# A change to a kernel

A Trainium2 kernel in raw Bass. Each change is traced through the code before it is run; then its result is given, and at the end why.

## The inputs

From the reference program:

~~~python
D_MODEL = 1024
BATCH = 1
SEQ = 1024
DEPTH = 2
DEC_BATCH = 8
DEC_SEQ = 4
PAST_LEN = 2048
PAGE_SIZE = 128
D_MIX = D_MODEL
H_A = 4
W_A = (3 * D_MIX) // 8
DV_A = W_A // H_A
DK_A = DV_A // 2
CHUNK_A = 128
POOL_WINDOWS = (2, 4, 8, 16)
G_B = 4
W_B = D_MIX // 4
CG_B = W_B // G_B
POOL_HIST = 15
DH_C = 64
W_C = D_MIX - W_A - W_B
H_C = W_C // DH_C
Q_BLOCK = 128
D_FF = 4 * D_MODEL
EPS = 1e-6
FGATE_BIAS_C = 3.0
IN_SIZES = (H_A * DK_A, H_A * DK_A, W_A, H_A, H_A, W_A, W_B, W_C, W_C, W_C, H_C)
N_IN = H_A * DK_A * 2 + W_A * 2 + H_A * 2 + W_B + W_C * 3 + H_C
kernel_name = "hymba_mlstm_pool_fox_decode_step"
_drawn_inputs = setup_inputs
def setup_inputs(seed: int = 0) -> dict:
    key = jax.random.key(seed)
    ks = jax.random.split(key, 26)
    f32 = jnp.float32
    def nrm(k, shape, s):
        return jax.random.normal(k, shape, f32) * s
    n_pages = PAST_LEN // PAGE_SIZE
    n_phys = (5 * DEC_BATCH * n_pages + 3) // 4
    page_table = jax.random.permutation(ks[0], n_phys)[:DEC_BATCH * n_pages].reshape(DEC_BATCH, n_pages).astype(jnp.int32)
    off_fa = col_offset(4)
    off_fc = col_offset(10)
    gate_off = jnp.zeros((N_IN,), f32)
    gate_off = gate_off.at[off_fa:off_fa + H_A].set(jnp.linspace(3.0, 6.0, H_A))
    gate_off = gate_off.at[off_fc:off_fc + H_C].set(FGATE_BIAS_C)
    return {
        "x_prompt": nrm(ks[1], (BATCH, SEQ, D_MODEL), 1.0),
        "x_sample": nrm(ks[2], (DEC_BATCH, DEC_SEQ, D_MODEL), 1.0),
        "c_prompt": nrm(ks[3], (BATCH, D_MODEL), 1.0),
        "c_sample": nrm(ks[4], (DEC_BATCH, D_MODEL), 1.0),
        "cache_k": nrm(ks[5], (DEPTH, n_phys, PAGE_SIZE, H_C, DH_C), 1.0),
        "cache_v": nrm(ks[6], (DEPTH, n_phys, PAGE_SIZE, H_C, DH_C), 1.0),
        "cache_logf": jax.nn.log_sigmoid(nrm(ks[7], (DEPTH, n_phys, PAGE_SIZE, H_C), 1.0) + FGATE_BIAS_C),
        "page_table": page_table,
        "state_C": nrm(ks[8], (DEPTH, DEC_BATCH, H_A, DV_A, DK_A), 0.1),
        "state_n": nrm(ks[9], (DEPTH, DEC_BATCH, H_A, DK_A), 0.1),
        "state_m": nrm(ks[10], (DEPTH, DEC_BATCH, H_A), 0.5),
        "state_pool": nrm(ks[11], (DEPTH, DEC_BATCH, POOL_HIST, W_B), 1.0),
        "w_ada": nrm(ks[12], (DEPTH, D_MODEL, 6 * D_MODEL), 0.5 * D_MODEL ** -0.5),
        "b_ada": nrm(ks[13], (DEPTH, 6 * D_MODEL), 0.02),
        "g_norm1": 1.0 + nrm(ks[14], (DEPTH, D_MODEL), 0.05),
        "g_norm2": 1.0 + nrm(ks[15], (DEPTH, D_MODEL), 0.05),
        "w_in": nrm(ks[16], (DEPTH, D_MODEL, N_IN), D_MODEL ** -0.5),
        "b_in": nrm(ks[17], (DEPTH, N_IN), 0.02) + gate_off[None, :],
        "g_head_a": 1.0 + nrm(ks[18], (DEPTH, H_A, DV_A), 0.05),
        "w_pool": nrm(ks[19], (DEPTH, G_B, CG_B, CG_B), CG_B ** -0.5),
        "s_pool": 1.0 + nrm(ks[20], (DEPTH, W_B), 0.1),
        "w_out": nrm(ks[21], (DEPTH, D_MIX, D_MODEL), D_MIX ** -0.5),
        "w_up": nrm(ks[22], (DEPTH, D_MODEL, D_FF), D_MODEL ** -0.5),
        "w_down": nrm(ks[23], (DEPTH, D_FF, D_MODEL), D_FF ** -0.5),
        "g_final": 1.0 + nrm(ks[24], (D_MODEL,), 0.05),
    }
def setup_inputs(seed=0):
    import zlib
    import numpy as np
    out = dict(_drawn_inputs(seed))
    spreads = {}
    factors = {'cache_logf': 4.945, 'g_head_a': 8.0, 's_pool': 3.16}
    for name, (base, spread) in spreads.items():
        noise = np.random.default_rng([zlib.crc32(name.encode()), seed]).standard_normal(out[name].shape)
        drawn = base * np.exp(spread * noise) if base else spread * noise
        out[name] = __import__('jax').numpy.asarray(drawn.astype(out[name].dtype))
    for name, factor in factors.items():
        out[name] = (out[name] * factor).astype(out[name].dtype)
    return out
~~~

## The kernel

This version passes the check below. Parts that the changes do not touch are left out, as marked.

~~~python
import numpy as np
import concourse.bass as bass
from concourse import mybir
from concourse.alu_op_type import AluOpType as ALU
F32, F32R, I32, BF16 = mybir.dt.float32, mybir.dt.float32r, mybir.dt.int32, mybir.dt.bfloat16
ACT = mybir.ActivationFunctionType
AXX = mybir.AxisListType.X
P = 128
LAYERS, DM, DFF = 2, 1024, 4096
SEQ, NB, NT = 1024, 8, 4
NS = NB * NT
TOK = SEQ + NS
NCH, CW = 3, TOK // 3
KT = DM // P
# ... lines 15 to 17 left out
HC, DH = 6, 64
HIST = 15
PAGES, PG = 16, 128
# ... lines 21 to 23 left out
BIG = 1e30
QA, KA, VA, GT, OA, U, QC, KC, VC, NF = 0, 2, 4, 7, 8, 11, 13, 16, 19, 22
SH1, SC1, G1, SH2, SC2, G2 = range(0, 48, 8)
def columns(spec):
    at, out = 0, {}
# ... lines 29 to 38 left out
def trunk(nc, xT, cT, consts, suffix, params, g_final, w_first, first_params, w_ada, next_params, w_in, w_out, w_ff, state, hist, kv, lfT, pages,
          y, o_k, o_v, o_lf, o_C, o_m, o_Cs, o_ms, o_pool, o_pools, x_spill, past_sums):
    at = [nc.sbuf_base + (-nc.sbuf_base) % 64]
# ... lines 42 to 51 left out
    ROW = TOK * 4
# ... lines 53 to 65 left out
    aH = tile("aH", [P, KT, TOK], aH0, F32R)
    aL = tile("aL", [P, KT, TOK], aL0, F32R)
    F = tile("F", [P, NF, TOK], F0)
# ... lines 69 to 84 left out
    PS = nc.alloc_psum_tensor("PS", [P, 8, 512], F32)
# ... lines 86 to 114 left out
    few = tile("few", [P, KT, NS], F0 + 20 * ROW + 2048)
    plain = [tile(f"plain{s}", [P, SEQ], F0 + (8 + s) * ROW) for s in range(4)]
# ... lines 117 to 119 left out
    SUMS = ("squared", "added")
    ROOTS = ("summed", "rooted", "inverted", "spread")
    HALVES = ("chain", "few", "scaled", "modded", "high", "low")
    def norm(name, parts):
        return {n: sem(f"{name}_{n}") for n in parts}
# ... lines 125 to 128 left out
    def add_square(dve, N, j, total, parts):
# ... lines 130 to 134 left out
        nc.vector.tensor_tensor(total[:], total[:], parts[j % 2][:], ALU.add).then_inc(N["added"], 1)
    i_norm = norm("start", SUMS)
    i_in, i_x, i_con, i_cond, i_sig, i_cs = (sem(f"start_{n}") for n in ("loaded", "rows_in", "constants", "conditions", "sigmoid", "silu"))
    i_seg, i_scan, i_off, i_sum, i_out, i_suf = (sem(f"start_{n}") for n in ("segments", "scanned", "offsets", "sums", "sums_out", "suffix"))
    i_g = [sem(f"start_gathered{l}") for l in range(LAYERS)]
    a_loaded = [sem(f"start_ada{s}") for s in range(4)]
    a_done, a_taken, a_folded, a_moved, a_padded = (sem(f"start_ada_{n}") for n in ("done", "taken", "folded", "moved", "padded"))
    pages_n = lfT.shape[0] // LAYERS
    HP = HC * PG
    Glf = [tile(f"Glf{l}", [P, HC, PG], aH0 + 4 * HP * l) for l in range(LAYERS)]
    seg = tile("seg", [P, HC, PG], aH0 + 4 * HP * LAYERS)
    suf = tile("suf", [P, P], aH0 + 4 * HP * (LAYERS + 1))
    none = tile("none", [(8 - HC) * NB, PAST // 4], aH0 + 4 * HP * (LAYERS + 1) + 512)
# ... lines 148 to 170 left out
            last.then_inc(N["spread"], 1)
            pe.wait_ge(N["spread"], half + 1)
    two = lambda ap: ap.rearrange("p (g n) -> p g n", g=2)
# ... lines 174 to 191 stand in the diff
            rs_ = PS[:, 5, 480:512].rearrange("p (o n) -> p o n", o=1).to_broadcast([P, KT, NS])
            link(nc.vector.tensor_tensor(few[:], x[:, :, SEQ:TOK], rs_, ALU.mult))
            link(nc.vector.tensor_tensor(f4, f4, token(sc), ALU.mult))
# ... lines 195 to 211 stand in the diff
        def landed(n):
            return 16 * sum(spot(i) == spot(n) for i in range(landed_before, n + 1))
        def load(sp, n):
            before = max((m for m in range(n) if spot(m) == spot(n)), default=-1)
            if before >= 0:
                sp.wait_ge(s["split"], before + 1)
            sp.dma_start(raw[spot(n)][:], source(n).rearrange("a p k n -> (a p) k n")).then_inc(loaded[spot(n)], 16)
        def split_high(pool, n):
# ... lines 220 to 222 left out
            nc.gpsimd.tensor_copy(home(n)[0][:], raw[spot(n)][:]).then_inc(s["high"], 1)
        def split_low(dve, n):
            wh, wl = home(n)
            dve.wait_ge(s["high"], n + 1)
            nc.vector.tensor_tensor(wl[:], raw[spot(n)][:], wh[:].bitcast(F32), ALU.subtract).then_inc(s["split"], 1)
        return s, load, split_high, split_low
    def part_product(p, part, k, high, low, home=None):
        wh, wl = home or (whi[p], wlo[p])
        for w, a in ((wh, high), (wh, low), (wl, high)):
            last = nc.tensor.matmul(PS[:, 3 * p + part, 0:CW], w[:, k, :], a[:, k, part * CW:(part + 1) * CW],
                                    start=k == 0 and w is wh and a is high, stop=k == KT - 1 and w is wl)
        return last
    def panel(pe, s, n, high, low, beside=None, after=None):
        pe.wait_ge(s["split"], n + 1)
        for part in range(NCH):
            if n >= 2:
                pe.wait_ge(s["room"], NCH * (n - 2) + part + 1)
            for k in range(KT):
                last = part_product(n % 2, part, k, high, low)
# ... lines 242 to 246 left out
    def panel_by_tile(pe, s, n, high, low, tile_ready, beside=None, after=None):
        pe.wait_ge(s["split"], n + 1)
        if n >= 2:
            pe.wait_ge(s["room"], NCH * (n - 1))
        for k in range(KT):
            tile_ready(k)
            for part in range(NCH):
                last = part_product(n % 2, part, k, high, low)
            if k == 2 and beside:
                beside(n)
# ... lines 257 to 272 stand in the diff
        act.wait_ge(s["done"], NCH * (n + 1))
        if n >= 2:
            act.wait_ge(s["used"], n - 1)
        nc.scalar.activation(three(ev[n % 2][:]), banks(n % 2), func).then_inc(s["room"], NCH)
    def add_residual(dve, link, s, n, gate, j):
        t = ev[n % 2]
        dve.wait_ge(s["room"], NCH * (n + 1))
        if n:
            dve.wait_ge(s["used"], n)
        link(nc.vector.tensor_tensor(res[:], t[:, SEQ:TOK].rearrange("p (b t) -> p b t", b=NB), per_token(mod[:, gate, 1:9]), ALU.mult))
        xs = x[:, j, SEQ:TOK].rearrange("p (b t) -> p b t", b=NB)
        nc.vector.tensor_tensor(xs, xs, res[:], ALU.add)
# ... lines 285 to 291 stand in the diff
    TURN = [BLOCKS // 2 + i for i in range(BLOCKS // 2)] + list(range(BLOCKS // 2))
    SUMMED_AT, SPREAD_AT = 5, 6
    squared_after = {1: (0, 1, 2, 3), 2: (4, 5), 3: (6, 7)}
    OFFSETS_AT = {2: 0, 3: 1}
    with nc.Block() as block:
        @block.sync
        def _(sp):
# ... lines 299 to 303 left out
            def sums_out(l):
                sp.wait_ge(i_sum, l + 1)
                for q in range(4):
                    sp.dma_start(past_sums[l, 8 * q:8 * q + HC].rearrange("h b (n s) -> (b n) h s", s=PG), Glf[l][q::4]).then_inc(i_out, 16)
# ... lines 308 to 325 left out
            for l in range(LAYERS):
                for q in range(4):
                    sp.dma_start(past_sums[l, 8 * q + HC:8 * q + 8].rearrange("r b n -> (r b) n"), none[:]).then_inc(i_out, 16)
# ... lines 329 to 338 left out
            for l in range(LAYERS):
# ... lines 340 to 343 left out
            sp.wait_ge(i_out, 16 * 8 * LAYERS)
        @block.gpsimd
        def _(pool):
# ... lines 347 to 349 left out
            for l in range(LAYERS):
# ... lines 351 to 356 left out
        def _(act):
            act.wait_ge(i_cond, 32)
            nc.scalar.activation(sig[:], cs[:].rearrange("p a b -> p (a b)"), ACT.Sigmoid).then_inc(i_sig, 1)
            for i in range(BLOCKS):
# ... lines 361 to 363 left out
                nc.scalar.activation(first_rows[i % 2][:], PS[:, i % 2, 0:256], ACT.Copy).then_inc(a_taken, 1)
                if i == SUMMED_AT:
                    root(act, i_norm)
# ... lines 367 to 372 stand in the diff
                pe.wait_ge(a_loaded[i % 4], 16 * (i // 4) + 16)
                if i >= 2:
                    pe.wait_ge(a_taken, i - 1)
# ... lines 376 to 380 left out
            def fold(i):
# ... lines 382 to 384 left out
                if i >= 2:
                    pe.wait_ge(a_moved, i - 1)
# ... lines 387 to 395 left out
            pe.wait_ge(a_padded, 2)
            for i in range(BLOCKS):
# ... lines 398 to 404 left out
                if i == SUMMED_AT:
                    pe.wait_ge(i_norm["added"], KT - 2)
                    pe.wait_ge(i_norm["squared"], KT)
                    sum_squares(pe, i_norm, ss, sq_last[(KT - 1) % 2])
                if i == SPREAD_AT:
                    spread_roots(pe, i_norm)
            fold(BLOCKS - 1)
        @block.vector
        def _(dve):
            nc.vector.memset(cw[:], 0.0).then_inc(a_padded, 1)
# ... lines 415 to 418 left out
            dve.wait_ge(a_padded, 1)
            nc.vector.tensor_copy(cw[:, :, 0:9], cs[:]).then_inc(a_padded, 1)
# ... lines 421 to 423 left out
            for l in range(LAYERS):
                dve.wait_ge(i_g[l], 16)
                g = Glf[l][:].rearrange("p h n -> p (h n)")
                nc.vector.tensor_tensor_scan(g, seg[:].rearrange("p h n -> p (h n)"), g, 0.0, ALU.mult, ALU.add).then_inc(i_scan, 1)
            dve.wait_ge(i_con, 32)
            for i in range(BLOCKS):
# ... lines 430 to 432 left out
                nc.vector.tensor_tensor(mod[:, at:at + 2, :], PS[:, 2 + i % 2, 0:32].rearrange("p (a n) -> p a n", a=2)[:, :, 0:9], b, ALU.add)\
                    .then_inc(a_moved, 1)
                if i in OFFSETS_AT:
# ... lines 436 to 438 left out
                    nc.vector.tensor_tensor(Glf[l][:], Glf[l][:], o, ALU.add).then_inc(i_sum, 1)
                for j in squared_after.get(i + 1, ()):
                    add_square(dve, i_norm, j, ss, sq_last)
                if i == BLOCKS // 2 - 1:
                    dve.wait_ge(a_moved, BLOCKS // 2)
                    scale_and_gain(SC1, nxt[:, NEXT["g1"]]).then_inc(a_padded, 1)
# ... lines 445 to 459 stand in the diff
    def scratch(name, base):
        S = {}
        at = base
# ... lines 463 to 465 left out
        S["plain"] = ([tile(f"{name}_wide{i}", [P, 2 * CW], at + 8 * CW * i) for i in range(2)],
                      [tile(f"{name}_thin{i}", [P, CW], at + 4 * CW * i) for i in range(4)])
        at += 16 * CW
        S["few"] = tile(f"{name}_few", [P, KT, NS], at)
# ... lines 470 to 474 left out
    def phase_norm(S, N, first, dest, sc, sh):
# ... lines 476 to 480 left out
        buffer = lambda ph, k: S["plain"][ph][k % (2, 4)[ph]]
# ... lines 482 to 504 left out
        def scale(dve, ph, k):
# ... lines 506 to 509 left out
            if k >= free:
                dve.wait_ge(N["low"], i - free + 1)
            nc.vector.scalar_tensor_tensor(pairs(ph, buffer(ph, k)[:]), pairs(ph, x[:, k, COLS[ph]]), mod[:, sc + k, 0:1], spread_to(ph),
                                           ALU.mult, ALU.mult).then_inc(N["scaled"], 1)
        def high(act, ph, k):
            act.wait_ge(N["scaled"], KT * (first + ph) + k + 1)
            nc.scalar.activation(dh[:, k, prompt(ph)], buffer(ph, k)[:, 0:tokens(ph)], ACT.Identity, bias=mod[:, sh + k, 0:1]).then_inc(N["high"], 1)
        def low(dve, ph, k):
            dve.wait_ge(N["high"], KT * (first + ph) + k + 1)
            r = prompt(ph)
            nc.vector.scalar_tensor_tensor(dl[:, k, r], buffer(ph, k)[:, 0:tokens(ph)], mod[:, sh + k, 0:1], dh[:, k, r].bitcast(F32),
                                           ALU.add, ALU.subtract).then_inc(N["low"], 1)
        def samples(dve, link):
# ... lines 523 to 530 left out
            nc.vector.tensor_tensor(dl[:, :, SEQ:TOK], few_[:], dh[:, :, SEQ:TOK].bitcast(F32), ALU.subtract).then_inc(N["few"], 1)
# ... lines 532 to 542 left out
    NPAN = len(ORDER)
# ... lines 544 to 577 left out
    def projection(l):
        begun = l > 0
        s, load, split_high, split_low = stream("in", lambda n: w_in[l * NPAN + n:l * NPAN + n + 1], spot=lambda n: n % 2 if n < 6 else 0,
                                                freed=lambda n: 5 if n == 2 else NCH * (n - 1) if n >= 2 else 0, landed_before=2 if begun else 0)
        N = norm("norm1", ROOTS + HALVES)
# ... lines 583 to 589 left out
        S = {n: sem(f"unit_{n}") for n in names}
# ... lines 591 to 612 left out
        with nc.Block() as block:
            @block.sync
            def _(sp):
# ... lines 616 to 625 left out
                for n in range(2, NPAN):
                    load(sp, n)
                    if n == 2:
                        sp.wait_ge(N["low"], KT)
# ... lines 630 to 642 left out
                sp.wait_ge(S["query"], CH + 1)
                sp.wait_ge(S["scaled"], CH + 1)
# ... lines 645 to 648 left out
                                 CT[64 * e:64 * e + 64].rearrange("p (b e) n -> p b e n", e=2)[:, :, e]).then_inc(late_store, 16)
                sp.wait_ge(s["room"], NCH * 18)
                sp.dma_start(o_k[bass.ds(l, 1)].rearrange("a p b n -> (a p) b n"), F[:, KC:KC + 3, :]).then_inc(late_store, 16)
                sp.wait_ge(S["state"], CH + 1)
# ... lines 653 to 666 stand in the diff
                def mask(u):
                    ch, n = UNITS[u]
                    pool.wait_ge(S["exp"], u + 1)
                    v_ = E[u % 2][0:n, :].rearrange("p (h t) -> p h t", h=HA)[:, :, 0:n]
                    nc.gpsimd.affine_select(out=v_, in_=v_, compare_op=ALU.is_ge, fill=0.0, base=0,
                                            pattern=[[0, HA], [1, n]], channel_multiplier=-1).then_inc(S["masked"], 1)
                if begun:
                    pool.sem_inc(s["high"], 2)
                nc.gpsimd.memset(R3[:], 0.0).then_inc(zeroed, 1)
                pool.wait_ge(N["scaled"], KT)
                pool.wait_ge(N["few"], 1)
# ... lines 678 to 681 left out
                pool.wait_ge(s["high"], 3)
                pool.wait_ge(s["room"], NCH)
# ... lines 684 to 687 left out
                pool.wait_ge(s["room"], 2 * NCH)
# ... lines 689 to 694 left out
                pool.wait_ge(s["split"], 6)
# ... lines 696 to 713 left out
            def _(pe):
                def third(n, part):
                    if part == 0:
                        pe.wait_ge(s["split"], n + 1)
                    pe.wait_ge(s["room"], (NCH * (n - 1) if n > 2 else 0) + part + 1)
# ... lines 719 to 723 left out
                def turn_rows():
# ... lines 725 to 727 left out
                    pe.wait_ge(s["room"], 2 * NCH)
# ... lines 729 to 742 left out
                def begin(u):
                    ch, n = UNITS[u]
                    t0 = ch * P
                    if u == 0:
                        pe.wait_ge(s["room"], NCH * START)
# ... lines 748 to 750 left out
                    pe.wait_ge(S["query"], u + 1)
# ... lines 752 to 761 left out
                    if u >= 1:
                        pe.wait_ge(S["keys"], u)
                        pe.wait_ge(S["scaled"], u)
# ... lines 765 to 775 left out
                def finish(u):
# ... lines 777 to 780 left out
                    pe.wait_ge(S["scaled"], u + 1)
# ... lines 782 to 797 left out
                    if ch < CH:
# ... lines 799 to 801 left out
                        last.then_inc(S["update"], 1)
                    else:
# ... lines 804 to 809 left out
                        last.then_inc(S["update"], 1)
# ... lines 811 to 821 left out
                def turn_values(t):
                    n = min(P, TOK - t * P)
                    if t == 0:
                        pe.wait_ge(s["room"], NCH * NPAN)
# ... lines 826 to 852 left out
                if begun:
                    pe.wait_ge(s["split"], 2)
                    sums(pe, 1)
                    for part in range(NCH):
                        if part == NCH - 1:
                            pe.wait_ge(N["few"], 1)
                        for n in range(2):
                            for k in range(KT):
                                if part == NCH - 1 and n == 0:
                                    pe.wait_ge(N["low"], k + 1)
                                last = part_product(n, part, k, aH, aL)
                                if part == 0 and n == 0 and k == 5:
# ... lines 865 to 872 stand in the diff
                    u = n - START
                    third(n, 0)
                    conditions(3 * (n - 2))
# ... lines 876 to 896 left out
            def _(act):
                def emptied(n, part):
                    r = ORDER[n]
                    act.wait_ge(s["done"], NCH * n + part + 1)
                    nc.scalar.activation(F[:, r, part * CW:(part + 1) * CW], PS[:, part, 0:CW], ACT.Sigmoid if OA <= r < OA + 3 else ACT.Identity,
                                         scale=con[:, CONST["scale"].start + r:CONST["scale"].start + r + 1],
                                         bias=par[:, PARAM["b_in"].start + r:PARAM["b_in"].start + r + 1]).then_inc(s["room"], 1)
                def emptied_first(n):
                    r = ORDER[n]
                    act.wait_ge(s["done"], 5 + n)
                    nc.scalar.activation(three(F[:, r, :]), banks(n), ACT.Identity, scale=con[:, CONST["scale"].start + r:CONST["scale"].start + r + 1],
                                         bias=par[:, PARAM["b_in"].start + r:PARAM["b_in"].start + r + 1]).then_inc(s["room"], NCH)
# ... lines 909 to 911 left out
                def query(u):
# ... lines 913 to 920 left out
                    last.then_inc(S["query"], 1)
# ... lines 922 to 925 left out
                def value(u):
                    ch, n = UNITS[u]
                    act.wait_ge(S["values"], u + 1)
                    if u >= 2:
                        act.wait_ge(S["update"], u if u == CH else u - 1)
# ... lines 931 to 952 left out
                link = chain_on(act, logs_done)
                if begun:
                    root_part(act, 1)
# ... lines 956 to 962 stand in the diff
                emptied_first(1)
                act.wait_ge(gated, 3)
                link(nc.scalar.activation(logs[:], Z, ACT.Abs))
                link(nc.scalar.activation(logs[:], logs[:], ACT.Exp, scale=-1.0))
                link(nc.scalar.activation(logs[:], logs[:], ACT.Ln, bias=1.0))
                for n in range(2, NPAN):
# ... lines 969 to 975 left out
                    if n == 18:
                        act.wait_ge(S["update"], CH)
# ... lines 978 to 983 left out
                    if n == START - 1:
                        query(0)
                    if 0 <= u <= CH:
                        value(u)
                        decay(u)
                        if u < CH:
                            query(u + 1)
                    emptied(n, 1)
                    take_rows(3 * (n - 2) + 1)
                    if n == 6:
                        act.wait_ge(turned_rows, 1)
                        act.wait_ge(s["split"], 6)
# ... lines 996 to 1016 left out
            def _(dve):
# ... lines 1018 to 1032 left out
                def maxima():
# ... lines 1034 to 1042 left out
                    whole, high = F[0:HC, GT, 0:SEQ], forget_high[0:HC, 0:SEQ]
# ... lines 1044 to 1051 left out
                    nc.vector.tensor_tensor(w[:, SEQ:TOK].rearrange("p (b t) -> p b t", b=NB), sam(R3), end(sam(Mrow), NB, NT),
                                            ALU.subtract).then_inc(rows_done, 1)
# ... lines 1054 to 1056 left out
                    nc.vector.tensor_tensor(sam(arow), per_token(m0), sam(Mrow), ALU.subtract).then_inc(rows_done, 1)
# ... lines 1058 to 1062 left out
                def averages(j):
                    if j == 0:
                        dve.wait_ge(s["room"], 4 * NCH)
# ... lines 1066 to 1103 left out
                def keys(u):
# ... lines 1105 to 1107 left out
                    if u >= 1:
                        dve.wait_ge(S["update"], u)
# ... lines 1110 to 1119 left out
                def scale_query(u):
# ... lines 1121 to 1123 left out
                    if u < CH:
                        nc.vector.tensor_tensor(qs[u % 2][:], F[:, QA:QA + 2, ch * P:ch * P + n], f_, ALU.mult)
                        nc.vector.tensor_copy(alast[:, :, ch:ch + 1], f_[:, :, n - 1:n]).then_inc(S["scaled"], 1)
# ... lines 1127 to 1136 left out
                    last.then_inc(S["scaled"], 1)
# ... lines 1138 to 1147 left out
                def renew(u):
                    ch, n = UNITS[u]
                    dve.wait_ge(S["update"], u + 1)
                    dve.wait_ge(S["out"], u + 1)
                    if u < CH:
                        if u == 0:
                            dve.wait_ge(zeroed, 6)
                        for h in range(HA):
                            j = h // 2
                            last = nc.vector.scalar_tensor_tensor(CT[hp(h), h, :], CT[hp(h), h, :], alast[hp(h), j, ch:ch + 1],
                                                                  PS[hp(h), 7, j * 97:(j + 1) * 97], ALU.mult, ALU.add)
                    else:
                        dve.wait_ge(late_load, 16)
                        for i in range(2 * NB):
                            b, j = divmod(i, 2)
                            last = nc.vector.scalar_tensor_tensor(C0[:, i, :], C0[:, i, :], alast[:, j, CH + b:CH + b + 1],
                                                                  PS[:, 4 + i // 4, (i % 4) * 97:(i % 4 + 1) * 97], ALU.mult, ALU.add)
                    last.then_inc(S["state"], 1)
                def square_heads(u):
# ... lines 1167 to 1178 left out
                    link(nc.vector.tensor_reduce(s2, h_, axis=AXX, op=ALU.add))
# ... lines 1180 to 1197 left out
                    last.then_inc(S["joined"], 1)
                if begun:
                    dve.sem_inc(s["split"], 2)
# ... lines 1201 to 1206 stand in the diff
                split_low(dve, 2)
                split_low(dve, 3)
                log_forget()
                split_low(dve, 4)
                maxima()
                split_low(dve, 5)
                averages(0)
                split_low(dve, 6)
                averages(1)
                for n in range(7, START + 1):
                    split_low(dve, n)
                for n in range(START, NPAN):
                    u = n - START
                    if n + 1 < NPAN:
                        split_low(dve, n + 1)
                    if u == 0:
# ... lines 1223 to 1225 left out
                        nc.vector.tensor_tensor(mod[:, first_cond:first_cond + mods, :], folded, b_, ALU.add).then_inc(ada_moved, 2 * KT)
# ... lines 1227 to 1259 left out
    GP = 4
    STEPS = PAGES // GP
# ... lines 1262 to 1266 left out
    early = (15, 16, 17, 18, 20)
    kv0 = [small0 + 3072 * i for i in early + tuple(i for i in range(22) if i not in early)] + [aH0 + 3072 * i for i in range(2)]
    assert small0 + 22 * 3072 + 1600 <= F0 + GT * ROW
    KVp = [tile(f"KVp{i}", [P, 2 * HC * DH], a) for i, a in enumerate(kv0)]
    RING = len(kv0) // GP
# ... lines 1272 to 1278 left out
    both = tile("both", [NB, 2, P], G0)
    top = tile("top", [NB, 32], G0 + 1024)
    low = tile("low", [P, 2 * NB], G0 + 1152)
    T1 = T0 + ROW
    Qb = tile("Qb", [P, NB, 3, 32], T1)
    PTs = [tile(f"PTs{i}", [P, GP, P], T1 + 3072 + 2048 * i) for i in range(2)]
    PN = tile("PN", [P, NB, NS], T1 + 7168)
# ... lines 1286 to 1288 left out
    cum = tile("cum", [HC, NB, NT], T1 + 12032)
    share = tile("share", [NB, P], T1 + 12160)
    LFn = tile("LFn", [P, NB, NT], T0 + 4 * ROW)
# ... lines 1292 to 1297 left out
    chunks = lambda u: units[u][1] // 4 + 1
    LAST = 3 * NB - 1
    assert LAST + 2 == NU + 1
# ... lines 1301 to 1306 stand in the diff
    def slot_table():
        def take(key, owner):
            slots.append((key, owner))
# ... lines 1310 to 1343 left out
    def attention(l):
        names = ("filled", "act", "dve", "qk", "low", "exp", "inverted", "new_out", "chain", "zero", "query", "cumulated", "fill", "min", "past_exp", "pad",
                 "past_mixed", "gap", "share", "weights", "selected", "masks", "rows")
        S = {n: sem(f"fox_{n}") for n in names}
# ... lines 1348 to 1360 left out
        with nc.Block() as block:
            @block.sync
            def _(sp):
                def sums_of(b):
                    rows = past_sums[bass.ds(l, 1), :, b].rearrange("a r (o n) -> (a r) o n", o=1).to_broadcast([32, NT, PAST // 4])
# ... lines 1366 to 1371 stand in the diff
                for i in range(STEPS, NB * STEPS):
                    b, step = divmod(i, STEPS)
                    if step == 0 and b >= 3:
                        is_full(sp, ("past turned", b - 3))
                        sums_of(b)
                    if (i - RING) % STEPS == 0:
                        numbers = {n: page_number(sp, n) for m in range(i, min(i + STEPS, NB * STEPS)) for n in pages_of(m)}
                    if i >= RING:
                        sp.wait_ge(S["past_mixed"], i - RING + 1)
                    for n in pages_of(i):
                        page_in(sp, l, n, numbers[n])
# ... lines 1383 to 1386 left out
            def _(pool):
# ... lines 1388 to 1390 left out
                            is_full(pool, ("forget", j - 1, e, 1))
                    nc.gpsimd.tensor_copy(row_spread[:], c("head", 32 + HC)[:, 2 * j * P:(2 * j + 2) * P]).then_inc(S["rows"], 1)
                spread_rows(0)
# ... lines 1394 to 1412 stand in the diff
                    nc.gpsimd.tensor_copy(LFb[b % 3][:, QW - NT:QW], LFn[:, b, :]).then_inc(S["fill"], 1)
                for i in range(NU):
                    b, part = divmod(i, 3)
# ... lines 1416 to 1418 left out
                    if part == 0:
                        pool.wait_ge(S["past_exp"], b + 1)
                        nc.gpsimd.tensor_copy(PN[:, b, NT * b:NT * b + NT], LFb[b % 3][:, QW - NT:QW]).then_inc(S["pad"], 1)
# ... lines 1422 to 1430 left out
            def _(pe):
# ... lines 1432 to 1439 left out
                def query_key(i):
                    j, qb = units[i]
                    if i:
                        pe.wait_ge(S["low"], 2 * i)
# ... lines 1444 to 1478 left out
                def new():
                    key = ("new",)
                    has_room(pe, key)
                    pe.wait_ge(S["query"], 6)
                    pe.wait_ge(S["cumulated"], NT)
# ... lines 1484 to 1490 left out
                def scores(b):
                    key = ("scores", b)
                    has_room(pe, key)
                    for step in range(STEPS):
                        i = b * STEPS + step
                        pe.wait_ge(kvl[i % RING], 16 * GP * (i // RING + 1))
# ... lines 1497 to 1536 left out
                def turn_stats():
# ... lines 1538 to 1541 left out
                    nc.tensor.transpose(PS[0:NB, bank[key], P:2 * P], low[:, NB:2 * NB], ident).then_inc(S["filled"], 1)
# ... lines 1543 to 1595 left out
            def _(dve):
                link = chain_on(dve, S["chain"])
                def forget(j):
                    for half in range(2):
# ... lines 1600 to 1603 left out
                        if j and half == 0:
                            dve.wait_ge(S["low"], 2 * CH * j)
                        nc.vector.tensor_copy(Fb[:, 0, half * 512:(half + 1) * 512], PS[:, bank[key], :]).then_inc(S["dve"], 1)
                def lows(i):
                    j, qb = units[i]
                    n = (qb + 1) * P
                    for e in range(2):
# ... lines 1611 to 1615 left out
                        nc.vector.tensor_tensor_reduce(out=Trow[i % 2][e][:, 0:n], in0=Fb[:, e, 0:n],
                                                       in1=PS[:, 2 * e:2 * e + 2, :].rearrange("p a n -> p (a n)")[:, 0:n],
                                                       scale=1.0, scalar=3.0e38, op0=ALU.add, op1=ALU.min,
                                                       accum_out=lowest[:, i % 4, e:e + 1]).then_inc(S["low"], 1)
                def new():
                    key = ("new",)
                    is_full(dve, key)
                    dve.wait_ge(S["zero"], 3)
# ... lines 1624 to 1628 left out
                def scores(b):
# ... lines 1630 to 1633 left out
                    nc.vector.tensor_tensor_reduce(out=s_, in0=s_, in1=PS[:, bank[key], :], scale=1.0, scalar=3.0e38,
                                                   op0=ALU.add, op1=ALU.min, accum_out=low[:, b:b + 1]).then_inc(S["dve"], 1)
                    is_empty(dve, key)
                    nc.vector.tensor_tensor(low[:, b:b + 1], low[:, b:b + 1], low[:, NB + b:NB + b + 1], ALU.min).then_inc(S["min"], 1)
# ... lines 1638 to 1655 left out
                def past_mixed(b):
# ... lines 1657 to 1664 left out
                    nc.vector.tensor_reduce(OsB[:, b, :], picked[:].rearrange("p h d -> p d h"), axis=AXX, op=ALU.add).then_inc(S["selected"], 1)
                def gather_stats():
# ... lines 1667 to 1671 left out
                    nc.vector.tensor_tensor(four(share[:]), wide_top, four(both[:, 0, :]), ALU.subtract).then_inc(S["gap"], 1)
# ... lines 1673 to 1692 left out
                for i in range(NU + 2):
# ... lines 1694 to 1719 left out
                    if i == LAST + 2:
                        is_full(dve, ("mixed", max(u for at_, u in enumerate(piece_user) if at_ % 6 < 2)))
                        dve.wait_ge(out_high, 1)
                        nc.vector.tensor_tensor(wlo[0][:], raw[0][:], whi[0][:].bitcast(F32), ALU.subtract).then_inc(out_split, 1)
                        picked_out()
            @block.scalar
            def _(act):
                copy = lambda out, in_: nc.scalar.activation(out, in_, ACT.Copy)
                def forget(j):
                    for half in range(2):
# ... lines 1730 to 1733 left out
                        if j and half == 0:
                            act.wait_ge(S["low"], 2 * CH * j)
                        copy(Fb[:, 1, half * 512:(half + 1) * 512], PS[:, bank[key], :]).then_inc(S["act"], 1)
                def exps(i, e):
                    n = (units[i][1] + 1) * P
                    act.wait_ge(S["low"], 2 * i + e + 1)
                    nc.scalar.activation(Trow[i % 2][e][:, 0:n], Trow[i % 2][e][:, 0:n], ACT.Exp, scale=-1.0,
                                         bias=lowest[:, i % 4, e:e + 1], accum_out=sums[:, i % 4, e:e + 1]).then_inc(S["exp"], 1)
                def past_exp(b):
                    act.wait_ge(S["min"], b + 1)
                    act.wait_ge(S["fill"], b + 1)
                    nc.scalar.activation(LFb[b % 3][:], LFb[b % 3][:], ACT.Exp, scale=-1.0, bias=low[:, b:b + 1],
                                         accum_out=low[:, NB + b:NB + b + 1]).then_inc(S["past_exp"], 1)
                def past_turned(b):
# ... lines 1748 to 1751 left out
                    copy(PTs[b % 2][:], PS[:, bank[key], :].rearrange("p (k n) -> p k n", k=GP)).then_inc(S["act"], 1)
# ... lines 1753 to 1771 left out
    def out_and_mlp(l):
# ... lines 1773 to 1799 left out
        s, load, split_high, split_low = stream("ff", lambda n: w_out[l * KT + n:l * KT + n + 1] if n < KT else
# ... lines 1801 to 1803 left out
        N = norm("norm2", SUMS + ROOTS + HALVES)
        reload, high, late_high, mixed, chain, residual, stored = (sem(f"out_{n}") for n in
# ... lines 1806 to 1818 left out
        with nc.Block() as block:
            @block.sync
            def _(sp):
# ... lines 1822 to 1824 left out
                for n in range(2, AHEAD):
# ... lines 1826 to 1833 left out
                    if n == KT:
                        sp.wait_ge(s["split"], KT)
# ... lines 1836 to 1839 left out
                if last_layer:
                    for ph in range(2):
                        for k in range(KT):
                            sp.wait_ge(N["scaled"], KT * (2 + ph) + k + 1)
# ... lines 1844 to 1858 left out
            def _(pe):
# ... lines 1860 to 1881 left out
                def by_phases(run, operands, ready):
                    n0 = START_OF[run]
                    sums, spread = (mid, end)[run][0:2]
                    if run:
                        pe.wait_ge(s["split"], n0 + 1)
                        pe.wait_ge(s["room"], NCH * (n0 - 1))
# ... lines 1888 to 1895 left out
                    for j, part in wide:
                        pe.wait_ge(s["split"], n0 + j + 1)
                        if j >= 2:
                            pe.wait_ge(s["room"], NCH * n0 + 2 * (j - 1))
                        elif run:
                            pe.wait_ge(s["room"], NCH * (n0 - 1 + j))
                        third(n0 + j, part, operands, (lambda k: ready(part, k)) if j == 0 else None)
                    for j in range(KT):
                        if j == 0:
                            ready(NCH - 1, KT - 1)
                        if j >= 2:
                            pe.wait_ge(s["room"], NCH * n0 + 2 * KT + j - 1)
# ... lines 1908 to 2014 left out
            def _(dve):
# ... lines 2016 to 2067 left out
                def by_phases(run):
                    _, _, _, invert, scale, _, low, _ = (mid, end)[run]
# ... lines 2070 to 2172 left out
        at = CONST["pair"].start + (h // 2) * P + 64 * (h % 2)
# ... lines 2174 to 2212 left out
        r, at = 64 * (g % 2), PARAM["wpool"].start + (g // 2) * P + 64 * (g % 2)
# ... lines 2214 to 2259 left out
        at = (slice(None),) * n
# ... lines 2261 to 2275 left out
~~~

## The check

Each version is built for the chip and then run in the instruction-level simulator with its race detector on. The run must end, and the outputs must be finite and agree with the reference within bounds. A version can fail by a data race, a semaphore race, a deadlock, NaN or inf, wrong values, a read of memory that it has not written, or a refusal by the build. The simulator fills memory that was never written with NaN and refuses most reads of bytes that still belong to an earlier tile.

## Change 1, to the kernel above

~~~diff
--- before.py
+++ after.py
@@ -174,18 +174,22 @@
     def root(act, N):
         act.wait_ge(N["summed"], 1)
         nc.scalar.activation(rr[:], PS[:, 7, 0:NQ + NS], ACT.Sqrt, bias=c("eps")).then_inc(N["rooted"], 1)
-    def modulate(act, N, sc, sh):
-        for k in range(KT):
+    def modulate(act, N, sc, sh, tiles=range(KT)):
+        for k in tiles:
             t = plain[k % 4]
             act.wait_ge(N["scaled"], k + 1)
             nc.scalar.activation(t[:], t[:], ACT.Identity, scale=mod[:, sc + k, 0:1], bias=mod[:, sh + k, 0:1]).then_inc(N["modded"], 1)
             act.wait_ge(N["modded"], k + 1)
             nc.scalar.activation(aH[:, k, 0:SEQ], t[:], ACT.Copy).then_inc(N["high"], 1)
+    def lower_half(dve, N, k):
+        dve.wait_ge(N["high"], k + 1)
+        nc.vector.tensor_tensor(aL[:, k, 0:SEQ], plain[k % 4][:], aH[:, k, 0:SEQ].bitcast(F32), ALU.subtract).then_inc(N["low"], 1)
+    def scale_tile(dve, N, k):
+        if k >= 4:
+            dve.wait_ge(N["low"], k - 3)
+        nc.vector.tensor_tensor(two(plain[k % 4][:]), two(x[:, k, 0:SEQ]), PS[:, 6:8, :], ALU.mult).then_inc(N["scaled"], 1)
     def scale_rows(dve, N, sc, sh):
         link = chain_on(dve, N["chain"])
-        def lower_half(k):
-            dve.wait_ge(N["high"], k + 1)
-            nc.vector.tensor_tensor(aL[:, k, 0:SEQ], plain[k % 4][:], aH[:, k, 0:SEQ].bitcast(F32), ALU.subtract).then_inc(N["low"], 1)
         def sample_columns():
             f4 = few[:].rearrange("p k (b t) -> p k b t", b=NB)
             token = lambda first: mod[:, first:first + KT, 1:9].rearrange("p k (b o) -> p k b o", o=1).to_broadcast([P, KT, NB, NT])
@@ -195,17 +199,13 @@
             link(nc.vector.tensor_tensor(f4, f4, token(sh), ALU.add))
             link(nc.vector.tensor_copy(aH[:, :, SEQ:TOK], few[:]))
             nc.vector.tensor_tensor(aL[:, :, SEQ:TOK], few[:], aH[:, :, SEQ:TOK].bitcast(F32), ALU.subtract).then_inc(N["few"], 1)
-        for k in range(KT):
-            if k >= 4:
-                dve.wait_ge(N["low"], k - 3)
-            if k >= SCALED_EARLY:
-                nc.vector.tensor_tensor(two(plain[k % 4][:]), two(x[:, k, 0:SEQ]), PS[:, 6:8, :], ALU.mult).then_inc(N["scaled"], 1)
-            if k == 0:
-                sample_columns()
-            if k >= 2:
-                lower_half(k - 2)
-        lower_half(KT - 2)
-        lower_half(KT - 1)
+        scale_tile(dve, N, SCALED_EARLY)
+        sample_columns()
+        lower_half(dve, N, 1)
+        for k in range(SCALED_EARLY + 1, KT):
+            scale_tile(dve, N, k)
+            lower_half(dve, N, k - 1)
+        lower_half(dve, N, KT - 1)
     def stream(name, source, spot=lambda n: n % 2, home=lambda n: (whi[n % 2], wlo[n % 2]), freed=lambda n: NCH * (n - 1) if n >= 2 else 0, landed_before=0):
         loaded = [sem(f"{name}_loaded{i}") for i in range(2)]
         s = {n: sem(f"{name}_{n}") for n in ("high", "split", "done", "room", "used")}
@@ -257,16 +257,18 @@
         last.then_inc(s["done"], NCH)
         if after:
             after(n)
-    def panel_pair(pe, s, n, high, low, tile_ready):
-        for p in (n, n + 1):
-            pe.wait_ge(s["split"], p + 1)
-            if p >= 2:
-                pe.wait_ge(s["room"], NCH * (p - 1))
+    def panel_pair(pe, s, N, high, low):
         for k in range(KT):
-            tile_ready(k)
-            for p in (n, n + 1):
-                for part in range(NCH):
-                    last = part_product(p % 2, part, k, high, low)
+            pe.wait_ge(N["low"], k + 1)
+            if k == 0:
+                for p in range(2):
+                    pe.wait_ge(s["split"], p + 1)
+                    for part in range(NCH - 1):
+                        part_product(p, part, k, high, low)
+                pe.wait_ge(N["few"], 1)
+            for p in range(2):
+                for part in range(NCH - 1 if k == 0 else 0, NCH):
+                    last = part_product(p, part, k, high, low)
                 if k == KT - 1:
                     last.then_inc(s["done"], NCH)
     def emptied_panel(act, s, n, func):
@@ -285,7 +287,7 @@
         nc.vector.scalar_tensor_tensor(x[:, j, 0:SEQ], t[:, 0:SEQ], mod[:, gate, 0:1], x[:, j, 0:SEQ], ALU.mult, ALU.add).then_inc(s["used"], 1)
     BLOCKS = 2 * KT // 2
     first = len(sems)
-    i_norm.update(norm("norm1", ROOTS + ("scaled",)))
+    i_norm.update(norm("norm1", ROOTS + ("scaled", "modded", "high", "low")))
     SCALED_EARLY = 2
     i_par = sem("in_parameters")
     i_w, first_load, first_high, first_low = stream("in", lambda n: w_in[n:n + 1])
@@ -367,6 +369,10 @@
                 for j in squared_after.get(i, ()):
                     act.wait_ge(i_x, 16 if j < KT // 2 else 32)
                     square(act, i_norm, j, ss, sq_last)
+            act.wait_ge(a_padded, 3)
+            act.wait_ge(a_moved, BLOCKS // 2 + 1)
+            act.wait_ge(i_out, 16 * 8 * LAYERS)
+            modulate(act, i_norm, SC1, SH1, range(1))
         @block.tensor
         def _(pe):
             def rows(i):
@@ -445,15 +451,16 @@
                 if i == SUMMED_AT - 1:
                     dve.wait_ge(i_norm["rooted"], 1)
                     nc.vector.reciprocal(rr[:], rr[:]).then_inc(i_norm["inverted"], 1)
-                if i == BLOCKS - 2:
+                if i == BLOCKS - 3:
                     dve.wait_ge(i_norm["spread"], 2)
                     for k in range(SCALED_EARLY):
-                        nc.vector.tensor_tensor(two(plain[k][:]), two(x[:, k, 0:SEQ]), PS[:, 6:8, :], ALU.mult).then_inc(i_norm["scaled"], 1)
-                    for n in range(2):
-                        first_low(dve, n)
+                        scale_tile(dve, i_norm, k)
+            first_low(dve, 0)
+            lower_half(dve, i_norm, 0)
+            dve.wait_ge(i_norm["low"], 1)
             dve.wait_ge(a_moved, BLOCKS)
             dve.wait_ge(a_padded, 3)
-            dve.wait_ge(i_w["split"], 2)
+            dve.wait_ge(i_w["split"], 1)
             dve.wait_ge(i_norm["scaled"], SCALED_EARLY)
     WIDE = (2 * CW, CW)
     COLS = (slice(0, 2 * CW), slice(2 * CW, TOK))
@@ -653,14 +660,13 @@
                 sp.dma_start(o_Cs[bass.ds(l, 1)].rearrange("a p b n -> (a p) b n"), C0[:]).then_inc(late_store, 16)
                 for n, page in enumerate([page_number(sp, n) for n in range(len(early))]):
                     page_in(sp, l, n, page)
-                numbers = {n: page_number(sp, n) for n in range(len(early), PAGES)}
+                first_numbers.update({n: page_number(sp, n) for n in range(len(early), PAGES)})
                 sp.wait_ge(s["done"], NCH * NPAN)
-                for n in range(len(early), 2 * GP):
-                    page_in(sp, l, n, numbers[n])
+                page_in(sp, l, len(early), first_numbers[len(early)])
                 sp.wait_ge(s["room"], NCH * NPAN)
                 sp.dma_start(o_v[bass.ds(l, 1)].rearrange("a p b n -> (a p) b n"), F[:, VC:VC + 3, :]).then_inc(row_store, 16)
-                for n in range(2 * GP, PAGES):
-                    page_in(sp, l, n, numbers[n])
+                for n in range(len(early) + 1, 2 * GP + 1):
+                    page_in(sp, l, n, first_numbers[n])
                 sp.wait_ge(late_store, 64)
             @block.gpsimd
             def _(pool):
@@ -865,8 +871,7 @@
                                     spread(pe, 1)
                             last.then_inc(s["done"], 1)
                 else:
-                    pe.wait_ge(N["few"], 1)
-                    panel_pair(pe, s, 0, aH, aL, lambda k: pe.wait_ge(N["low"], k + 1))
+                    panel_pair(pe, s, N, aH, aL)
                 nc.tensor.matmul(PS[:, 6, 0:3 * P], ident, con[:, CONST["head"]][:, 0:3 * P], start=True, stop=True).then_inc(ada_clean, 1)
                 pe.wait_ge(ada_clean, 1)
                 for n in range(2, NPAN):
@@ -956,7 +961,7 @@
                     for k in range(KT):
                         high_part(act, 1, k)
                 else:
-                    modulate(act, N, SC1, SH1)
+                    modulate(act, N, SC1, SH1, range(1, KT))
                 act.wait_ge(biased, 1)
                 act.wait_ge(spilled, 16)
                 emptied_first(0)
@@ -1201,6 +1206,7 @@
                     invert_part(dve, 1)
                     finish_norm(dve, link)
                 else:
+                    split_low(dve, 1)
                     scale_rows(dve, N, SC1, SH1)
                 dve.wait_ge(par_loaded, 16)
                 nc.vector.tensor_tensor(pr("b_in"), pr("b_in"), c("scale"), ALU.mult).then_inc(biased, 1)
@@ -1301,6 +1307,7 @@
     slots = []
     def page_number(sp, n):
         return sp.value_load(ptab[0:1, n:n + 1], min_val=0, max_val=kv.shape[1] - 1)
+    first_numbers = {}
     def page_in(sp, l, n, page):
         step = n // GP
         sp.dma_start(KVp[n % (GP * RING)][:], kv[bass.ds(l, 1), bass.ds(page, 1)].rearrange("a c p n -> (a c p) n")).then_inc(sem(f"fox_kv{step % RING}"), 16)
@@ -1366,6 +1373,8 @@
                     sp.dma_start(LFb[b % 3][:, 0:QW - NT], rows).then_inc(lfl[b % 3], 16)
                 def pages_of(i):
                     return range(i * GP, (i + 1) * GP)
+                for n in range(2 * GP + 1, PAGES):
+                    page_in(sp, l, n, first_numbers[n])
                 for b in range(3):
                     sums_of(b)
                 numbers = {n: page_number(sp, n) for i in range(STEPS, RING) for n in pages_of(i)}
@@ -1394,19 +1403,19 @@
                 nc.gpsimd.tensor_copy(one_hot[:], ident).then_inc(S["masks"], 1)
                 nc.gpsimd.tensor_copy(future[:], c("tri")).then_inc(S["masks"], 1)
                 nc.gpsimd.memset(Qb[:], 0.0).then_inc(S["zero"], 1)
-                nc.gpsimd.memset(LFn[:], BIG).then_inc(S["zero"], 1)
-                nc.gpsimd.memset(PN[:], 0.0).then_inc(S["zero"], 1)
                 nc.gpsimd.tensor_copy(cum[:], LC[0:HC, SEQ:TOK].rearrange("p (b t) -> p b t", b=NB)).then_inc(S["cumulated"], 1)
-                pool.wait_ge(S["zero"], 3)
+                pool.wait_ge(S["zero"], 1)
                 for j in range(3):
+                    pool.wait_ge(S["cumulated"], j + 1)
+                    nc.gpsimd.tensor_tensor(cum[:, :, j + 1], cum[:, :, j], cum[:, :, j + 1], ALU.add).then_inc(S["cumulated"], 1)
                     for e in range(2):
                         r = hp(e)
                         h = 2 * j + e
                         nc.gpsimd.tensor_copy(Qb[r, :, j, h * NT:(h + 1) * NT], F[r, QC + j, SEQ:TOK].rearrange("p (b t) -> p b t", b=NB))\
                             .then_inc(S["query"], 1)
-                for t in range(1, NT):
-                    pool.wait_ge(S["cumulated"], t)
-                    nc.gpsimd.tensor_tensor(cum[:, :, t], cum[:, :, t - 1], cum[:, :, t], ALU.add).then_inc(S["cumulated"], 1)
+                pool.wait_ge(S["query"], 6)
+                nc.gpsimd.memset(LFn[:], BIG).then_inc(S["zero"], 1)
+                nc.gpsimd.memset(PN[:], 0.0).then_inc(S["zero"], 1)
                 def fill(b):
                     if b >= 3:
                         pool.wait_ge(S["pad"], b - 2)
~~~

### Trace

1. Hunks in order.
 - `modulate` gains `tiles`; `lower_half` and `scale_tile` move out (plain[k%4], aH/aL tile k, PS banks 6-7, N scaled/modded/high/low).
 - `scale_rows` now covers scaling of tiles 2..7 and lowering of 1..7.
 - `panel_pair` takes N and splits k=0 into parts 0-1, then part 2 (banks 0..5).
 - `i_norm` gains modded, high, low.
 - Start ACT adds `modulate(..., range(1))` after three waits.
 - Start DVE scales tiles 0,1 at i=5 rather than i=6; `first_low` only for 0; adds `lower_half(0)`; end waits change.
 - Projection SP: page numbers go to `first_numbers`; page 5, then 6..8 after room.
 - Projection PE calls the new panel_pair; ACT `range(1, KT)`; DVE adds `split_low(dve, 1)`.
 - New dict; attention SP issues pages 9..15.
 - Attention pool reorders Qb, cum, query, LFn, PN.

2. Semaphore names and lifetime. `i_norm.update(norm("norm1", ROOTS + ("scaled", "modded", "high", "low")))` stands after `first = len(sems)`, as scaled did. `norm` makes `sem("norm1_high")` and so on; projection asks for `norm("norm1", ROOTS + HALVES)`, the same names. So scaled enters layer 0 at 2, and modded, high and low at 1 each. The reset code is not printed; the new names sit in the same group as "scaled", whose carry-over was already relied on.

3. Can start ACT read `mod` too early? TURN is [4,5,6,7,0,1,2,3]; each trip moves two columns. SC1=8, so columns 8..15 come from i=0..3, and the gain step raises a_padded to 3 after i=3. SH1 column 0 is in block 0, moved at i=4, which makes a_moved 5 = `BLOCKS // 2 + 1`. Both increments come from DVE in order. Scale and bias for tile 0 are final at those waits.

4. aH tile 0 against the sums. aH[:,0,0:SEQ] is bytes 0..4095 from aH0. Glf0 is 0..3071, Glf1 3072..6143. SP reads both by DMA in `sums_out`: four DMAs a layer, plus four of `none` a layer, 16 each, 256 in all. ACT waits `16 * 8 * LAYERS` = 256, which is every increment, so partial DMA completions cannot satisfy it. The Trainium skill's DMA page says only the full count means all data landed. Each `sums_out` waited i_sum, which follows DVE's offset add, itself after the PE sums. Glf is dead there.

5. Does start deadlock? DVE after move 5 waits spread 2. PE issues `spread_roots` in trip 6. The final `fold(BLOCKS - 1)` outside the loop indicates that trip 6 carries fold(5); the loop's first lines are unprinted. Spread needs inverted, raised by DVE at i=4, and rows(6) needs a_taken 5 from ACT, whose root at i=5 is fed by summed in PE trip 5. fold(5) needs a_moved 4. Nothing in PE through trip 6 needs DVE past i=4, even if fold(6) came before the spread (a_moved 5). ACT's new tail waits scaled 1 (DVE i=5) and i_out (after i=3). DVE then waits high 1. The chain goes forward only.

6. Earlier overwrite of plain[0], plain[1]: these are F0+8*ROW and F0+9*ROW, now written while PE may still run rows 7. Where the ada slots lie is left out. Four blocks of [128, 8, 256] fp32 would take 32768 bytes, under 8*ROW = 33792, which is compatible with plain starting at row 8; no overlap is shown. The residents of aL tile 0 during start are also left out; DVE writes it after move 7, hence after fold(7) and all PE row reads. That bounds most of the exposure.

7. Start DVE tail. `first_low(0)` waits high 1 and raises split to 1. `lower_half(0)` waits N high 1 and reads plain[0] after ACT's copy. The end waits `low` 1, split 1, scaled 2. In projection `split_low(1)` waits s["high"] 2, uses raw[1], whi[1] and wlo[1] (spot 1%2), raising split to 2. SP's load of n=2 needs split 1 and n=3 needs split 2; the raw halves are not overwritten before their subtraction.

8. `scale_rows` by hand. scale_tile(2): plain[2], no wait, scaled 3. Samples read bank 5. lower_half(1): high 2 from ACT k=1, whose scaled 2 is carried; low 2. k=3: scaled 4, lower_half(2), low 3. k=4: waits low 1, plain[0] rewritten after lower_half(0); lower_half(3). k=5 needs low 2, k=6 low 3, k=7 low 4; at k=7 low is already 6. lower_half(7) gives 8. ACT k=1 waits modded 2, starting from 1. Each slot's last reader is the low increment waited on, so no stale tile.

9. `panel_pair`. k=0: low 1, split 1, parts 0 and 1 to banks 0,1; split 2, banks 3,4. Columns 0..703 lie within aH/aL[:,0,0:1024], written in start. Is bank 5 safe? DVE reads PS[:,5,480:512] in `sample_columns`; PE waits few 1 before part 2, the only writer of bank 5, and the only part reaching columns 1024..1055. The PSUM page makes two engines on a bank and quadrant an error; DVE's other reads are banks 6-7, and the write to bank 6 comes after low 8, which follows scale 7. Each bank's first matmul has start at k=0, once, and accumulates from there. At k=7 done becomes 3 then 6; emptied_first waits 5 and 6, both met at 6 when all is complete. Waits dropped (room, p>=2) never applied to p=0,1.

10. Pages. `first_numbers` holds 5..15. Page 5 after done, 6..8 after room, the rest in attention: none earlier than before. Step 2's semaphore gets page 8 in one block and 9..11 in the next, all 64 before `16 * GP * (...)` is met. RING is 24/4=6, so pages 9..15 use fresh slots this layer. The new SP lines come before `sums_of` and any further `page_number`, with no wait. Question: do the loaded values stay valid across blocks, and do registers suffice? The dict holds 11 values; of these only 9..15 are used in attention, before its own page numbers are loaded. The register limit is not printed and the Trainium skill does not say; nothing visible invalidates a value. Layer 1 updates the keys before its own attention.

11. Pool in attention. zero 1 is the Qb memset, the only increment issued before that wait; query copies follow. cum copy gives cumulated 1; j=0,1,2 wait 1,2,3 and add columns 1,2,3, ending at 4 = NT, which PE awaits. Queries reach 6. Then LFn and PN raise zero to 3; DVE `new` waits 3 before touching LFn. The removed pool wait on zero 3 also ordered PN's memset before pool's own copy into PN, and the GPSIMD page says consecutive Pool instructions are no barrier between cores. That copy waits `past_exp` b+1, which waits min b+1 from DVE, after DVE's `zero` 3 wait if `new` precedes `scores` on DVE; the trip lines are left out, but past_exp also needs fill, whose LFn data comes from `new`. Both operations work on the same partitions. The memsets fit their queue without a cycle: pool's wait on query 6 concerns its own copies.

12. Weighing. No fault is met on any printed schedule. The riskiest new access is ACT's write of aH tile 0 over Glf in start, closed by `act.wait_ge(i_out, 16 * 8 * LAYERS)`. Remaining doubt lies in the unprinted start layout (aL0, ada slots) and in seven register values held across blocks. The forecast is that the version passes.

Verdict before the run: it passes the check (chance of passing: 81 in 100).

### Result

The version passed the check. It also gave the right result on a Trainium2 chip.

## Why change 1 passed

A near version failed with a data race:

~~~text
RaceCondition: Serialization hazard (Pool instruction with Q7 core 0 writing SBUF partitions 64-79 then Pool instruction with Q7 core 4 writing SBUF partitions 64-79): the earlier instruction is Pool instruction #65 and engine Pool is only synchronized with Pool instructions through #60 when the current instruction issues; two Q7 cores both reading, or both writing, the same 16 SBUF partitions at the same time can corrupt data and hang the Pool engine (seen on trn2 hardware). Make the Pool engine wait for the earlier instruction's completion before it issues the current one.
Earlier instruction:
[cut]
~~~

From that version to this one:

~~~diff
--- before.py
+++ after.py
@@ -1414,4 +1414,5 @@
                         nc.gpsimd.tensor_copy(Qb[r, :, j, h * NT:(h + 1) * NT], F[r, QC + j, SEQ:TOK].rearrange("p (b t) -> p b t", b=NB))\
                             .then_inc(S["query"], 1)
+                pool.wait_ge(S["query"], 6)
                 nc.gpsimd.memset(LFn[:], BIG).then_inc(S["zero"], 1)
                 nc.gpsimd.memset(PN[:], 0.0).then_inc(S["zero"], 1)
~~~

The change moves the `LFn` and `PN` memsets from before the six query copies to directly after them on Pool. Each copy into `Qb[r, ...]` takes one half of the partitions, `r = hp(e)`. `hp` is unprinted, but the message places the earlier writer at partitions 64-79 with core 0, so the e=1 copy starts at partition 64.

The memset of `LFn` starts at partition 0, so core 4 writes 64-79. The deciding rule is the message's: two Q7 cores must not write the same 16 partitions unless Pool waits for the earlier instruction. The GPSIMD page agrees that program order does not hold one core behind another.

The near version lacks only `pool.wait_ge(S["query"], 6)` before these memsets. The message names instruction #65 by number; it is likely the last copy (j=2, e=1). The printed order fits: the wait for `cumulated` 3 covers the second addition, and counting back from #65 over two copies, the third addition and two more copies gives #60, the stated synchronisation.

Six copies raise `query` to 6, so the wait covers them all. Before the loop, `pool.wait_ge(S["zero"], 1)` does the same for the `Qb` memset. The additions cover six partitions and use core 0, as the e=0 copies do there.

The trace in hindsight. The forecast was right, but its reasons missed the near version's fault. Step 11 reached the place and read the new wait only as one that "concerns its own copies"; it never compared start partitions of the last copy and the `LFn` memset. It applied the rule about cores only to the `PN` memset and the later copy into `PN`.

Step 6 rested on the unprinted ada and `aL` layout, step 2 on unprinted reset code, step 5 on the unprinted PE trip, and step 11 on the unprinted order of `new` and `scores`. The pass in the simulator and the right result on the chip settle step 10's doubt for this program: seven page numbers held across blocks built and gave right values.

To carry over. When Pool instructions are reordered, compare the start partitions of neighbours touching the same 16 partitions: if these differ, different Q7 cores serve them, and Pool must wait for the earlier one's completion, even when the tiles differ.
